# A change to a kernel

A Trainium2 kernel in Tile. Each change is traced through the code before it is run; then its result is given, and at the end why.

## The inputs

From the reference program:

~~~python
D_MODEL = 1024
BATCH = 1
SEQ = 1024
DEPTH = 2
N_MIXERS = 2
HG_HEADS = 8
HG_DK = D_MODEL // HG_HEADS
HG_DV = D_MODEL // HG_HEADS
HG_KDIM = HG_HEADS * HG_DK
HG_VDIM = HG_HEADS * HG_DV
HG_CHUNK = 64
N_HGRN = (DEPTH + 1) // 2
LRU_WIDTH = D_MODEL
LRU_BLOCKS = 4
LRU_BW = LRU_WIDTH // LRU_BLOCKS
CONV_WIDTH = 4
LRU_C = 8.0
N_LRU = DEPTH // 2
D_FF = ((8 * D_MODEL // 3 + 255) // 256) * 256
EPS = 1e-6
kernel_name = "hgrn2_rglru_interleaved_trunk"
_drawn_inputs = setup_inputs
def setup_inputs(seed: int = 0) -> dict:
    key = jax.random.key(seed)
    ks = jax.random.split(key, 24)
    f32 = jnp.float32
    D = D_MODEL
    def nrm(k, shape, fan_in):
        return jax.random.normal(k, shape, f32) * (fan_in ** -0.5)
    x = jax.random.normal(ks[0], (BATCH, SEQ, D), f32)
    norm_mix = 1.0 + 0.02 * jax.random.normal(ks[1], (DEPTH, D), f32)
    norm_ffn = 1.0 + 0.02 * jax.random.normal(ks[2], (DEPTH, D), f32)
    norm_final = 1.0 + 0.02 * jax.random.normal(ks[3], (D,), f32)
    hgrn_w_in = nrm(ks[4], (N_HGRN, D, 2 * HG_KDIM + 2 * HG_VDIM), D)
    hgrn_lb = 0.1 * jax.random.normal(ks[5], (N_HGRN + 1, HG_KDIM), f32)
    hgrn_norm = 1.0 + 0.02 * jax.random.normal(ks[6], (N_HGRN, HG_DV), f32)
    hgrn_w_out = nrm(ks[7], (N_HGRN, HG_VDIM, D), HG_VDIM)
    lru_w_in = nrm(ks[8], (N_LRU, D, 2 * LRU_WIDTH), D)
    lru_conv_w = nrm(ks[9], (N_LRU, CONV_WIDTH, LRU_WIDTH), CONV_WIDTH)
    lru_conv_b = 0.01 * jax.random.normal(ks[10], (N_LRU, LRU_WIDTH), f32)
    lru_wa = nrm(ks[11], (N_LRU, LRU_BLOCKS, LRU_BW, LRU_BW), LRU_BW)
    lru_ba = 0.01 * jax.random.normal(ks[12], (N_LRU, LRU_WIDTH), f32)
    lru_wx = nrm(ks[13], (N_LRU, LRU_BLOCKS, LRU_BW, LRU_BW), LRU_BW)
    lru_bx = 0.01 * jax.random.normal(ks[14], (N_LRU, LRU_WIDTH), f32)
    a0 = jax.random.uniform(ks[15], (N_LRU, LRU_WIDTH), f32, 0.9, 0.999)
    s = a0 ** (1.0 / LRU_C)
    lru_lambda = jnp.log(s) - jnp.log1p(-s)
    lru_w_out = nrm(ks[16], (N_LRU, LRU_WIDTH, D), LRU_WIDTH)
    ffn_w_in = nrm(ks[17], (DEPTH, D, 2 * D_FF), D)
    ffn_w_out = nrm(ks[18], (DEPTH, D_FF, D), D_FF)
    return {"x": x, "norm_mix": norm_mix, "norm_ffn": norm_ffn, "norm_final": norm_final,
            "hgrn_w_in": hgrn_w_in, "hgrn_lb": hgrn_lb, "hgrn_norm": hgrn_norm, "hgrn_w_out": hgrn_w_out,
            "lru_w_in": lru_w_in, "lru_conv_w": lru_conv_w, "lru_conv_b": lru_conv_b,
            "lru_wa": lru_wa, "lru_ba": lru_ba, "lru_wx": lru_wx, "lru_bx": lru_bx,
            "lru_lambda": lru_lambda, "lru_w_out": lru_w_out,
            "ffn_w_in": ffn_w_in, "ffn_w_out": ffn_w_out}
def setup_inputs(seed=0):
    import zlib
    import numpy as np
    out = dict(_drawn_inputs(seed))
    spreads = {}
    factors = {'norm_ffn': 2.933,
     'norm_final': 27.164,
     'hgrn_lb': 6.736,
     'hgrn_norm': 4.136,
     'lru_ba': 200.0,
     'lru_bx': 64.0,
     'lru_conv_b': 8.0,
     'lru_wa': 3.044}
    for name, (base, spread) in spreads.items():
        noise = np.random.default_rng([zlib.crc32(name.encode()), seed]).standard_normal(out[name].shape)
        drawn = base * np.exp(spread * noise) if base else spread * noise
        out[name] = __import__('jax').numpy.asarray(drawn.astype(out[name].dtype))
    for name, factor in factors.items():
        out[name] = (out[name] * factor).astype(out[name].dtype)
    return out
~~~

## The kernel

This version passes the check below.

~~~python
from contextlib import ExitStack
import concourse.bass as bass
import concourse.tile as tile
from concourse import mybir
from concourse.masks import make_identity
from concourse._compat import with_exitstack
F32 = mybir.dt.float32
F32R = mybir.dt.float32r
I32 = mybir.dt.int32
U8 = mybir.dt.uint8
AF = mybir.ActivationFunctionType
ALU = mybir.AluOpType
P = 128
H = 512
EPS = 1e-6
GELU_C = 0.7978845608028654
N_ST, N_BC, N_OUT = 7000.0, 3000.0, 1500.0
G_LV, G_PK, G_PU, G_PO, LAG = 1300.0, 1000.0, 1500.0, 5500.0, 1000.0
@with_exitstack
def tile_trunk(
    ctx: ExitStack,
    tc: tile.TileContext,
    x: bass.AP,
    norm_mix: bass.AP,
    norm_ffn: bass.AP,
    norm_final: bass.AP,
    hgrn_w_in: bass.AP,
    hgrn_lb: bass.AP,
    hgrn_norm: bass.AP,
    hgrn_w_out: bass.AP,
    lru_w_in: bass.AP,
    lru_conv_w: bass.AP,
    lru_conv_b: bass.AP,
    lru_wa: bass.AP,
    lru_ba: bass.AP,
    lru_wx: bass.AP,
    lru_bx: bass.AP,
    lru_lambda: bass.AP,
    lru_w_out: bass.AP,
    ffn_w_in: bass.AP,
    ffn_w_out: bass.AP,
    out: bass.AP,
    stop: int = 99,
):
    nc = tc.nc
    _, S, D = x.shape
    KT = D // P
    NHALF = S // H
    CPH = H // P
    DFF = ffn_w_out.shape[1]
    NH = hgrn_w_in.shape[2] // (4 * P)
    NB = lru_wa.shape[1]
    cp = ctx.enter_context(tc.tile_pool(name="const", bufs=1))
    sp = ctx.enter_context(tc.tile_pool(name="work", bufs=2))
    ps = ctx.enter_context(tc.tile_pool(name="psum", bufs=8, space=bass.MemoryType.PSUM))
    dp = ctx.enter_context(tc.tile_pool(name="spill", bufs=1, space=bass.MemoryType.DRAM))
    keep = tc.keep_in_program_order
    fix = [True]
    def ordered(f):
        def g(*args, **kwargs):
            ins = f(*args, **kwargs)
            return keep(ins) if fix[0] else ins
        return g
    tt = ordered(nc.vector.tensor_tensor)
    ts = ordered(nc.vector.tensor_scalar)
    stt = ordered(nc.vector.scalar_tensor_tensor)
    vcopy = ordered(nc.vector.tensor_copy)
    act = ordered(nc.scalar.activation)
    dma = ordered(nc.sync.dma_start)
    mm = nc.tensor.matmul
    BUFS = {"slab": 57, "raw": 3, "whi": 6, "wlo": 6, "F": 1}
    def t2k(tag, name, dtype=F32):
        return sp.tile([P, H], dtype, tag=tag, name=name, bufs=BUFS.get(tag, 2))
    def slab(name, dtype=F32):
        return t2k("slab", name, dtype)
    def psb(name):
        return ps.tile([P, H], F32, tag="p", name=name, bufs=8)
    def pe(ins):
        return keep(ins)
    ident = cp.tile([P, P], F32, name="ident")
    make_identity(nc, ident[:])
    ones = cp.tile([P, P], F32, name="ones")
    nc.vector.memset(ones[:], 1.0)
    identi = cp.tile([P, P], U8, name="identi")
    nc.vector.tensor_copy(identi[:], ident[:])
    masks = {}
    for m in (1, 2, 4, 8, 16, 32):
        mf = t2k("D", f"mf{m}")[:, :P]
        nc.gpsimd.memset(mf, 0.0)
        v = mf.rearrange("p (b h m) -> p b h m", h=2, m=m)[:, :, 1, :]
        nc.gpsimd.memset(v, 1.0)
        nb = P // (2 * m)
        nc.gpsimd.affine_select(
            out=v, in_=v, pattern=[[-2 * m, nb], [0, m]], compare_op=ALU.is_ge, fill=0.0, base=0, channel_multiplier=1
        )
        nc.gpsimd.affine_select(
            out=v, in_=v, pattern=[[2 * m, nb], [0, m]], compare_op=ALU.is_ge, fill=0.0, base=m - 1, channel_multiplier=-1
        )
        mi = cp.tile([P, P], U8, name=f"mask{m}")
        nc.gpsimd.tensor_copy(mi[:], mf)
        masks[m] = mi
    xT = [cp.tile([P, S], F32, name=f"xT{d}") for d in range(KT)]
    def half_of(d, half):
        return xT[d][:, half * H : (half + 1) * H]
    ss0 = [cp.tile([P, CPH, 2], F32, name=f"ss0_{half}") for half in range(NHALF)]
    xr = {}
    def load_x(half):
        for j in range(D // H):
            for i in range(CPH):
                t0 = half * H + i * P
                xr[half, i, j] = slab(f"xr{half}_{i}_{j}")
                dma(xr[half, i, j][:], x[0, t0 : t0 + P, j * H : (j + 1) * H])
    def turn_x(half, ds, copy):
        for d in ds:
            pt = psb(f"ptx{half}_{d}")
            dj = (d * P) % H
            for i in range(CPH):
                pe(nc.tensor.transpose(pt[:, i * P : (i + 1) * P], xr[half, i, d * P // H][:, dj : dj + P], ident[:]))
            copy(half_of(d, half), pt[:])
    def square_x(half, i, j):
        junk = t2k("A", f"junk{half}_{i}_{j}")
        act(junk[:], xr[half, i, j][:], AF.Square, accum_out=ss0[half][:, i, j : j + 1])
    def factors_x(half):
        st = sp.tile([P, CPH], F32, tag="st0", name=f"st0_{half}")
        tt(st[:], ss0[half][:, :, 0], ss0[half][:, :, 1], ALU.add)
        return rsqrt(f"n0{half}", st[:], 1.0 / D, CPH)
    def split(name, src, tag="slab", lo_engine=None):
        hi = t2k({"slab": "slab", "w": "whi"}[tag], f"hi_{name}", F32R)
        lo = t2k({"slab": "slab", "w": "wlo"}[tag], f"lo_{name}", F32R)
        act(hi[:], src, AF.Copy)
        (lo_engine.tensor_tensor if lo_engine else tt)(lo[:], src, hi[:], ALU.subtract)
        return hi, lo
    def load(name, src, shape):
        raw = sp.tile(shape, F32, tag="raw", name=f"raw_{name}", bufs=BUFS["raw"])
        dma(raw[:], src)
        return raw
    def w_cols(name, w, c0, tag="w"):
        raw = load(name, w[:, c0 : c0 + P].rearrange("(k p) f -> p k f", p=P), [P, KT, P])
        res = []
        for j in range(KT // 4):
            hi, lo = split(f"{name}_{j}", raw[:, 4 * j : 4 * j + 4, :].rearrange("p k f -> p (k f)"), tag)
            res += [(hi[:, k * P : (k + 1) * P], lo[:, k * P : (k + 1) * P]) for k in range(4)]
        return res
    def w_row(name, w, r):
        raw = load(name, w[r : r + P, :], [P, D])
        res = []
        for j in range(D // H):
            hi, lo = split(f"{name}_{j}", raw[:, j * H : (j + 1) * H], "w")
            res += [(hi[:, k * P : (k + 1) * P], lo[:, k * P : (k + 1) * P]) for k in range(4)]
        return res
    clock = [0.0]
    jobs, cores = [], []
    def step(c):
        try:
            c[1] = clock[0] + next(c[0])
        except StopIteration:
            (cores if c in cores else jobs).remove(c)
    def tick(ns):
        clock[0] += ns
        for c in jobs[:]:
            if c[1] <= clock[0]:
                step(c)
        for c in cores[:2]:
            if c[1] <= clock[0] and (c is cores[0] or cores[0][2]["tail"]):
                step(c)
    def start(gen):
        c = [gen, clock[0]]
        jobs.append(c)
        return c
    def finish(c):
        while c in jobs:
            step(c)
    def gemm(pt, ops, first=True, last=True, skip=False, ns=648):
        n = len(ops)
        for i, ((wh, wl), (xh, xl)) in enumerate(ops):
            st = (first and i == 0, last and i == n - 1)
            pe(mm(pt, wh, xh, start=st[0], stop=False, skip_group_check=skip))
            pe(mm(pt, wh, xl, start=False, stop=False, skip_group_check=skip))
            pe(mm(pt, wl, xh, start=False, stop=st[1], skip_group_check=skip))
            tick(ns)
    def rsqrt(name, src, scale, n):
        m = sp.tile([P, n], F32, tag="rs_m", name=f"rm_{name}")
        ts(m[:], src, scale, EPS, ALU.mult, ALU.add)
        yi = sp.tile([P, n], I32, tag="rs_i", name=f"ri_{name}")
        ts(yi[:], m[:].bitcast(I32), -0.5, 1597463007.0, ALU.mult, ALU.add)
        y = yi[:].bitcast(F32)
        for it in range(3):
            a = sp.tile([P, n], F32, tag="rs_a", name=f"ra_{name}_{it}")
            yn = sp.tile([P, n], F32, tag="rs_y", name=f"ry_{name}_{it}")
            tt(a[:], y, y, ALU.mult)
            stt(a[:], a[:], -0.5, m[:], ALU.mult, ALU.mult)
            stt(yn[:], a[:], 1.5, y, ALU.add, ALU.mult)
            y = yn[:]
        return y
    def norm_stats(name, half):
        acc = t2k("u", f"acc_{name}")
        act(acc[:], half_of(0, half), AF.Square)
        for d in range(1, KT):
            sq = t2k("A", f"sq_{name}_{d}")
            act(sq[:], half_of(d, half), AF.Square)
            tt(acc[:], acc[:], sq[:], ALU.add)
        yield N_ST
        st = psb(f"st_{name}")
        for i in range(CPH):
            pe(mm(st[:, i : i + 1], acc[:, i * P : (i + 1) * P], ones[:, 0:1], start=True, stop=True))
        return rsqrt(name, st[:, :CPH], 1.0 / D, CPH)
    def row_scale(name, rs):
        dg = sp.tile([P, CPH, P], F32, tag="slab", name=f"dg_{name}", bufs=BUFS["slab"])
        tt(
            dg[:],
            ident[:].unsqueeze(1).to_broadcast([P, CPH, P]),
            rs.unsqueeze(2).to_broadcast([P, CPH, P]),
            ALU.mult,
        )
        yield N_BC
        bc = psb(f"bc_{name}")
        for i in range(CPH):
            pe(mm(bc[:, i * P : (i + 1) * P], ones[:], dg[:, i, :], start=True, stop=True))
        return bc
    hn = {}
    def norm_half(name, wname, wi, half, rs=None):
        nm = f"{name}{half}"
        if rs is None:
            rs = yield from norm_stats(nm, half)
        bc = yield from row_scale(nm, rs)
        hn[half] = []
        for d in range(KT):
            h = slab(f"hf_{nm}_{d}")
            stt(h[:], half_of(d, half), pc(wname, wi * KT + d), bc[:], ALU.mult, ALU.mult)
            hi, lo = split(f"hn_{nm}_{d}", h[:], lo_engine=nc.gpsimd if d % 2 else None)
            hn[half].append((hi[:], lo[:]))
            yield 0.0
    sops = {}
    def norm_strassen(name, wname, wi, half):
        nm = f"{name}{half}"
        rs = yield from norm_stats(nm, half)
        bc = yield from row_scale(nm, rs)
        K2 = KT // 2
        def normed(d):
            h = slab(f"hs_{nm}_{d}")
            stt(h[:], half_of(d, half), pc(wname, wi * KT + d), bc[:], ALU.mult, ALU.mult)
            return h
        if half == 0:
            sops["f"] = []
            for d in range(KT):
                h = normed(d)
                sops["f"].append(h)
                key = "11" if d < K2 else "21"
                sops.setdefault(key, []).append(split(f"b_{nm}_{d}", h[:], lo_engine=nc.gpsimd if d % 2 else None))
            return
        b11, b21 = sops["f"][:K2], sops["f"][K2:]
        b12, b22, t3 = [], [], []
        sops["t2"] = []
        for j in range(K2):
            b12.append(normed(j))
            b22.append(normed(K2 + j))
            t = slab(f"t3_{nm}_{j}")
            tt(t[:], b22[j][:], b12[j][:], ALU.subtract)
            t3.append(t)
            t = slab(f"t2_{nm}_{j}")
            tt(t[:], t3[j][:], b11[j][:], ALU.add)
            sops["t2"].append(split(f"t2_{nm}_{j}", t[:], lo_engine=nc.gpsimd))
            tt(b11[j][:], b12[j][:], b11[j][:], ALU.subtract)
            tt(b21[j][:], t[:], b21[j][:], ALU.subtract)
        for k, v in (("t1", b11), ("t3", t3), ("t4", b21), ("22", b22)):
            sops[k] = [
                split(f"{k}_{nm}_{j}", v[j][:], lo_engine=nc.gpsimd if j % 3 == 1 else None) for j in range(K2)
            ]
    def hn_ops(ws, half):
        return list(zip(ws, hn[half]))
    def add_x(d, half, po):
        xs = half_of(d, half)
        tt(xs, xs, po[:], ALU.add)
    def lower_bounds():
        lbm, lb0, lb1, omlb = small("lbm"), small("lb0"), small("lb1"), small("omlb")
        tt(lbm[:], pcs("lb", 0, KT), pcs("lb", KT, KT), ALU.max)
        tt(lb0[:], pcs("lb", 0, KT), lbm[:], ALU.subtract)
        tt(lb1[:], pcs("lb", KT, KT), lbm[:], ALU.subtract)
        act(lb0[:], lb0[:], AF.Exp)
        act(lb1[:], lb1[:], AF.Exp)
        tt(lb0[:], lb0[:], lb1[:], ALU.add)
        nc.vector.reciprocal(lb0[:], lb0[:])
        tt(omlb[:], lb1[:], lb0[:], ALU.mult)
        return omlb
    def hgrn(norms, after):
        w_in, w_out = hgrn_w_in[0], hgrn_w_out[0]
        KD = NH * P
        omlb = lower_bounds()
        ats = [sp.tile([P, CPH, P], F32, tag="slab", name=f"at{i}", bufs=BUFS["slab"]) for i in range(2)]
        for a in ats:
            nc.gpsimd.memset(a[:], 0.0)
        n_at = [0]
        state = {}
        def core(h, half, hd, qt, ft, kt, gt, vt, sink, flags):
            nm = f"{h}_{half}"
            ct = lambda a, c: a[:, c * P : (c + 1) * P]
            at = ats[n_at[0] % 2]
            n_at[0] += 1
            lv = psb(f"lv0_{nm}")
            for c in range(CPH):
                pe(mm(ct(lv, c), ct(kt, c), ct(qt, c), start=True, stop=True))
            nc.vector.copy_predicated(
                at[:], identi[:].unsqueeze(1).to_broadcast([P, CPH, P]), lv[:].rearrange("p (c t) -> p c t", t=P)
            )
            qp = t2k("D", f"qp_{nm}")
            tt(qp[:], qt[:], ft[:], ALU.mult)
            yield G_LV
            Tt = t2k("F", f"T_{nm}")
            T, off, m = ft[:], 0, 1
            while m < P:
                lv = psb(f"lv{m}_{nm}")
                if m < 64:
                    for c in range(CPH):
                        pe(mm(ct(lv, c), ct(kt, c), ct(qp, c), start=True, stop=True))
                    sel = lambda a: a.rearrange("p c (b h m) -> p c b h m", h=2, m=m)[:, :, :, 1, :]
                    msk = masks[m][:].rearrange("p (b h m) -> p b h m", h=2, m=m)[:, :, 1, :]
                    msk = msk.unsqueeze(1).to_broadcast([P, CPH, P // (2 * m), m])
                else:
                    for c in range(CPH):
                        pe(
                            mm(
                                lv[0:64, c * 64 : (c + 1) * 64],
                                kt[:, c * P : c * P + 64],
                                qp[:, c * P + 64 : (c + 1) * P],
                                start=True,
                                stop=True,
                            )
                        )
                n2 = H // (2 * m)
                Tv = T.rearrange("p (n h) -> p n h", h=2)
                qv = qp[:].rearrange("p (n h m) -> p n h m", h=2, m=m)[:, :, 1, :]
                kv = kt[:].rearrange("p (n h m) -> p n h m", h=2, m=m)[:, :, 0, :]
                tt(kv, kv, Tv[:, :, 1:2].to_broadcast([P, n2, m]), ALU.mult)
                tt(qv, qv, Tv[:, :, 0:1].to_broadcast([P, n2, m]), ALU.mult)
                Tn = Tt[:, off : off + n2]
                off += n2
                tt(Tn, Tv[:, :, 0], Tv[:, :, 1], ALU.mult)
                if m < 64:
                    nc.vector.copy_predicated(sel(at[:]), msk, sel(lv[:].rearrange("p (c t) -> p c t", t=P)))
                else:
                    nc.scalar.copy(at[0:64, :, 64:P], lv[0:64, : CPH * 64].rearrange("p (c t) -> p c t", t=64))
                T, m = Tn, 2 * m
                yield G_LV
            pk = psb(f"pk_{nm}")
            for c in range(CPH):
                pe(nc.tensor.transpose(ct(pk, c), ct(kt, c), ident[:]))
            kT = slab(f"kT_{nm}")
            act(kT[:], pk[:], AF.Copy)
            yield G_PK
            pu = psb(f"pu_{nm}")
            vs = lambda c: vt[c // 2][:, (c % 2) * 2 * P + hd * P : (c % 2) * 2 * P + (hd + 1) * P]
            Ss = [state.get(h)]
            St = slab(f"S_{nm}")
            for c in range(CPH):
                pe(mm(ct(pu, c), ct(kT, c), vs(c), start=True, stop=True))
            for c in range(CPH):
                if half == NHALF - 1 and c == CPH - 1:
                    continue
                S1 = ct(St, c)
                if Ss[-1] is None:
                    nc.vector.tensor_copy(S1, ct(pu, c))
                else:
                    stt(S1, Ss[-1], T[:, c : c + 1], ct(pu, c), ALU.mult, ALU.add)
                Ss.append(S1)
            state[h] = Ss[-1]
            yield G_PU
            po = psb(f"po_{nm}")
            for c in range(CPH):
                pe(mm(ct(po, c), at[:, c, :], vs(c), start=True, stop=Ss[c] is None))
                if Ss[c] is not None:
                    pe(mm(ct(po, c), ct(qp, c), Ss[c], start=False, stop=True))
            sq = t2k("A", f"osq_{nm}")
            act(sq[:], po[:], AF.Square)
            ss = sp.tile([P, CPH], F32, tag="ss", name=f"ss_{nm}")
            nc.vector.tensor_reduce(
                ss[:], sq[:].rearrange("p (c v) -> p c v", v=P), mybir.AxisListType.X, ALU.add
            )
            rs = rsqrt(f"o{nm}", ss[:], 1.0 / P, CPH)
            on = slab(f"on_{nm}")
            tt(
                on[:].rearrange("p (c v) -> p c v", v=P),
                po[:].rearrange("p (c v) -> p c v", v=P),
                rs.unsqueeze(2).to_broadcast([P, CPH, P]),
                ALU.mult,
            )
            flags["tail"] = True
            yield G_PO
            pt = psb(f"pt_{nm}")
            for c in range(CPH):
                pe(nc.tensor.transpose(ct(pt, c), ct(on, c), ident[:]))
            og = t2k("B", f"og_{nm}")
            stt(og[:], pt[:], pc("hn", 0), gt[:], ALU.mult, ALU.mult)
            sink[half] = split(f"o{nm}", og[:])
        def silu_from(o, name, pt):
            sg = t2k("A", f"sg_{name}")
            act(sg[:], pt[:], AF.Sigmoid)
            tt(o[:], sg[:], pt[:], ALU.mult)
            return o
        def drain(n=0):
            while len(cores) > n:
                step(cores[0])
        def drain_tail(n=0):
            for c in cores[: max(len(cores) - n, 0)]:
                while c in cores and not c[2]["tail"]:
                    step(c)
        def value_weights(hp):
            c0 = 2 * KD + hp * 2 * P
            wv = []
            for j in range(2):
                raw = load(
                    f"v{hp}_{j}",
                    w_in[j * H : (j + 1) * H, c0 : c0 + 2 * P].rearrange("(k p) f -> p k f", p=P),
                    [P, KT // 2, 2 * P],
                )
                for i in range(2):
                    src = raw[:, 2 * i : 2 * i + 2, :].rearrange("p k f -> p (k f)")
                    hi, lo = split(f"v{hp}_{j}_{i}", src, "w", None if hp else nc.gpsimd)
                    wv += [(hi[:, k * 2 * P : (k + 1) * 2 * P], lo[:, k * 2 * P : (k + 1) * 2 * P]) for k in range(2)]
            return wv
        def values_start(wv, side):
            pvs = [psb(f"pv_0_0_{c2}") for c2 in range(CPH // 2)]
            for k in range(KT):
                side(k)
                (xh, xl), (wh, wl) = hn[0][k], wv[k]
                for c in range(CPH):
                    t = slice(c * P, (c + 1) * P)
                    o = pvs[c // 2][:, (c % 2) * 2 * P : (c % 2 + 1) * 2 * P]
                    pe(mm(o, xh[:, t], wh, start=k == 0 and c % 2 == 0, stop=False, skip_group_check=True))
                    pe(mm(o, xh[:, t], wl, start=False, stop=False, skip_group_check=True))
                    pe(mm(o, xl[:, t], wh, start=False, stop=k == KT - 1, skip_group_check=True))
            vt = []
            for c2 in range(CPH // 2):
                vt.append(slab(f"vt_0_0_{c2}"))
                act(vt[-1][:], pvs[c2][:], AF.Copy)
            return vt
        def values(hp, half, wv):
            vt = []
            for c2 in range(CPH // 2):
                pv = psb(f"pv_{hp}_{half}_{c2}")
                for cc in range(2):
                    t = slice((2 * c2 + cc) * P, (2 * c2 + cc + 1) * P)
                    ops = [((xh[:, t], xl[:, t]), w) for (xh, xl), w in zip(hn[half], wv)]
                    gemm(pv[:, cc * 2 * P : (cc + 1) * 2 * P], ops, ns=327)
                if c2 == 0 and hp:
                    drain_tail(1 - half)
                vt.append(slab(f"vt_{hp}_{half}_{c2}"))
                act(vt[-1][:], pv[:], AF.Copy)
            return vt
        def unit(h, half, hd, ws, vt, sink):
            wf, wq, wg = ws
            nm = f"{h}_{half}"
            pf = psb(f"pf_{nm}")
            gemm(pf[:], hn_ops(wf, half))
            drain_tail(1)
            kt = slab(f"k_{nm}")
            ft = t2k("E", f"f_{nm}")
            act(kt[:], pf[:], AF.Sigmoid, scale=-1.0)
            ts(kt[:], kt[:], omlb[:, h : h + 1], None, ALU.mult)
            ts(ft[:], kt[:], -1.0, 1.0, ALU.mult, ALU.add)
            pq = psb(f"pq_{nm}")
            gemm(pq[:], hn_ops(wq, half))
            qt = silu_from(t2k("B", f"q_{nm}"), f"q{nm}", pq)
            pg = psb(f"pg_{nm}")
            gemm(pg[:], hn_ops(wg, half))
            drain(1)
            gt = silu_from(slab(f"g_{nm}"), f"g{nm}", pg)
            flags = {"tail": False}
            cores.append([core(h, half, hd, qt, ft, kt, gt, vt, sink, flags), clock[0] + LAG, flags])
        def out_head(h, sink, ws, halves=range(NHALF)):
            for d in range(KT):
                for hf in halves:
                    while cores and hf not in sink:
                        step(cores[0])
                    po = psb(f"ho_{h}_{d}_{hf}")
                    gemm(po[:], [(ws[d], (sink[hf][0][:], sink[hf][1][:]))])
                    add_x(d, hf, po)
        def out_w(h):
            return w_row(f"ho{h}", w_out, h * P)
        todo = []
        for h in range(NH):
            hp, hd = h // 2, h % 2
            sink = {}
            if hd == 0:
                wv = value_weights(hp)
                if h == 0:
                    vts = [values_start(wv, norms[0])]
                    n1 = norms[1]()
                else:
                    vts = [values(hp, half, wv) for half in range(NHALF)]
            ws = [
                w_cols(f"{n}{h}", w_in, c0 + h * P, "slab" if h == 0 and c0 != KD else "w")
                for n, c0 in (("f", KD), ("q", 0), ("g", 3 * KD))
            ]
            fix[0] = False
            unit(h, 0, hd, ws, vts[0], sink)
            if h == 0:
                finish(n1)
                vts.append(values(hp, 1, wv))
            unit(h, 1, hd, ws, vts[1], sink)
            todo.append((h, sink))
            if 1 <= h < NH - 2:
                out_head(*todo[0], out_w(todo[0][0]))
                todo.pop(0)
        a, b, c = todo
        out_head(*a, out_w(a[0]))
        wb, wc = out_w(b[0]), out_w(c[0])
        out_head(*b, wb, [0])
        out_head(*c, wc, [0])
        n0 = start(after(0))
        out_head(*b, wb, [1])
        out_head(*c, wc, [1])
        drain()
        return [n0, start(after(1))]
    def decay_rates():
        sw, sden, ssq, sser = small("sw"), small("sden"), small("ssq"), small("sser")
        nhz, ncz = small("nhz"), small("ncz")
        lam = pcs("lam", 0, KT)
        keep(act(sw[:], lam, AF.Abs))
        act(sw[:], sw[:], AF.Exp, scale=-1.0)
        keep(ts(sden[:], sw[:], 2.0, None, ALU.add))
        nc.vector.reciprocal(sden[:], sden[:])
        tt(sw[:], sw[:], sden[:], ALU.mult)
        tt(ssq[:], sw[:], sw[:], ALU.mult)
        ts(sser[:], ssq[:], 1.0 / 17, 1.0 / 15, ALU.mult, ALU.add)
        for n in (13, 11, 9, 7, 5, 3, 1):
            tt(sser[:], sser[:], ssq[:], ALU.mult)
            ts(sser[:], sser[:], 1.0 / n, None, ALU.add)
        tt(sser[:], sser[:], sw[:], ALU.mult)
        ts(sw[:], lam, -1.0, 0.0, ALU.mult, ALU.max)
        stt(sw[:], sser[:], 2.0, sw[:], ALU.mult, ALU.add)
        ts(nhz[:], sw[:], 4.0, None, ALU.mult)
        ts(ncz[:], sw[:], -8.0, None, ALU.mult)
        return nhz, ncz
    def lru(norms, after):
        w_in, w_out = lru_w_in[0], lru_w_out[0]
        TB = lru_wa.shape[2] // P
        W = NB * TB * P
        tails, carry = {}, {}
        nhz, ncz = decay_rates()
        def conv_half(n, half, ws):
            res = []
            for i in range(TB):
                c = n * TB + i
                nm = f"{c}_{half}"
                pu = psb(f"pu_{nm}")
                gemm(pu[:], hn_ops(ws[i], half))
                uc = slab(f"uc_{nm}")
                ts(uc[:], pu[:], pc("cw", 3 * KT + c), pc("cb", c), ALU.mult, ALU.add)
                for s in (1, 2, 3):
                    w = pc("cw", (3 - s) * KT + c)
                    stt(uc[:, s:H], pu[:, 0 : H - s], w, uc[:, s:H], ALU.mult, ALU.add)
                    if half:
                        stt(uc[:, 0:s], tails[c][:, 3 - s : 3], w, uc[:, 0:s], ALU.mult, ALU.add)
                if half + 1 < NHALF:
                    tails[c] = sp.tile([P, 3], F32, tag="tail", name=f"tail_{nm}")
                    nc.vector.tensor_copy(tails[c][:], pu[:, H - 3 : H])
                res.append((uc, split(f"uc{nm}", uc[:])))
            return res
        def conv_w(n):
            return [w_cols(f"u{n * TB + i}", w_in, W + (n * TB + i) * P) for i in range(TB)]
        def gelu_w(c):
            return w_cols(f"y{c}", w_in, c * P)
        def gelu2(c, half, wy):
            nm = f"{c}_{half}"
            py = psb(f"py_{nm}")
            gemm(py[:], hn_ops(wy, half))
            y2 = slab(f"y2_{nm}")
            act(y2[:], py[:], AF.Square)
            ts(y2[:], y2[:], 0.044715, 1.0, ALU.mult, ALU.add)
            tt(y2[:], y2[:], py[:], ALU.mult)
            keep(act(y2[:], y2[:], AF.Tanh, scale=GELU_C))
            stt(y2[:], y2[:], 1.0, py[:], ALU.add, ALU.mult)
            return y2
        def recur(n, ucs, y2s):
            wab = []
            for gname, w in (("a", lru_wa[0]), ("x", lru_wx[0])):
                raw = load(f"{gname}{n}", w[n].rearrange("(k p) f -> p k f", p=P), [P, TB, TB * P])
                wab.append(split(f"{gname}{n}", raw[:].rearrange("p k f -> p (k f)"), "w"))
            res = {}
            for half in range(NHALF):
                gates, ths = [], []
                for i in range(TB):
                    c = n * TB + i
                    nm = f"{c}_{half}"
                    for gi, bname in enumerate(("ba", "bx")):
                        pg = psb(f"pg{gi}_{nm}")
                        wh, wl = wab[gi]
                        cols = [slice((k * TB + i) * P, (k * TB + i + 1) * P) for k in range(TB)]
                        us = [ucs[half][k][1] for k in range(TB)]
                        gemm(
                            pg[:],
                            [((wh[:, q], wl[:, q]), (u[0][:], u[1][:])) for q, u in zip(cols, us)],
                        )
                        g = t2k("E" if gi else "B", f"gt{gi}_{nm}")
                        keep(act(g[:], pg[:], AF.Sigmoid, bias=pc(bname, c)))
                        gates.append(g)
                for i in range(TB):
                    c = n * TB + i
                    ths.append(t2k("D", f"th_{c}_{half}"))
                    keep(act(ths[i][:], gates[2 * i][:], AF.Tanh, scale=nhz[:, c : c + 1]))
                for i in range(TB):
                    c = n * TB + i
                    r, th = gates[2 * i], ths[i]
                    keep(act(r[:], r[:], AF.Exp, scale=ncz[:, c : c + 1]))
                    stt(th[:], r[:], 1.0, th[:], ALU.add, ALU.mult)
                    ts(r[:], th[:], -1.0, 1.0, ALU.mult, ALU.add)
                    stt(th[:], r[:], 1.0, th[:], ALU.add, ALU.mult)
                for i in range(TB):
                    c = n * TB + i
                    nm = f"{c}_{half}"
                    r, ig, th = gates[2 * i], gates[2 * i + 1], ths[i]
                    uc, y2 = ucs[half][i][0], y2s[i, half]
                    keep(act(th[:], th[:], AF.Sqrt))
                    tt(ig[:], ig[:], uc[:], ALU.mult)
                    tt(th[:], th[:], ig[:], ALU.mult)
                    hs = t2k("A", f"hs_{nm}")
                    nc.vector.tensor_tensor_scan(
                        hs[:], r[:], th[:], carry[c][:] if half else 0.0, ALU.mult, ALU.add
                    )
                    if half + 1 < NHALF:
                        carry[c] = sp.tile([P, 1], F32, tag="carry", name=f"carry_{nm}")
                        nc.vector.tensor_copy(carry[c][:], hs[:, H - 1 : H])
                    stt(y2[:], hs[:], 0.5, y2[:], ALU.mult, ALU.mult)
                    res[i, half] = split(f"my{nm}", y2[:])
            return res
        def project(n, my, ws, halves=range(NHALF)):
            for d in range(KT):
                for hf in halves:
                    po = psb(f"po_l{n}_{d}_{hf}")
                    ms = [my[i, hf] for i in range(TB)]
                    gemm(po[:], [(w[d], (m[0][:], m[1][:])) for w, m in zip(ws, ms)])
                    add_x(d, hf, po)
        def project_w(n):
            return [w_row(f"lo{n}_{i}", w_out, (n * TB + i) * P) for i in range(TB)]
        finish(norms[0])
        prev = None
        for n in range(NB):
            wu = conv_w(n)
            ucs = [conv_half(n, 0, wu)]
            y2s = {}
            c0 = n * TB
            if n == 0:
                wy = gelu_w(c0)
                y2s[0, 0] = gelu2(c0, 0, wy)
                finish(norms[1])
                ucs.append(conv_half(n, 1, wu))
                y2s[0, 1] = gelu2(c0, 1, wy)
            else:
                ucs.append(conv_half(n, 1, wu))
                if n < NB - 1:
                    project(n - 1, prev, project_w(n - 1))
            for i in range(1 if n == 0 else 0, TB):
                wy = gelu_w(c0 + i)
                for half in range(NHALF):
                    y2s[i, half] = gelu2(c0 + i, half, wy)
            my = recur(n, ucs, y2s)
            if n == NB - 1:
                project(n - 1, prev, project_w(n - 1))
            prev = my
        ws = project_w(NB - 1)
        project(NB - 1, prev, ws, [0])
        n0 = start(after(0))
        project(NB - 1, prev, ws, [1])
        return [n0, start(after(1))]
    def ffn(l, norms, after):
        w_in, w_out = ffn_w_in[l], ffn_w_out[l]
        NF = DFF // P
        K2 = KT // 2
        hd = [dp.tile([P, S], F32, name=f"hd{l}_{f}") for f in range(NF)]
        flat = lambda r, j: r[:, K2 * j : K2 * (j + 1), :].rearrange("p k f -> p (k f)")
        add = nc.gpsimd.tensor_tensor
        def product(pt, name, src, op, first=True):
            hi, lo = split(name, src, "w")
            ks = [slice(k * P, (k + 1) * P) for k in range(K2)]
            ops = [((hi[:, k], lo[:, k]), (o[0][:], o[1][:])) for k, o in zip(ks, sops[op])]
            gemm(pt[:], ops, first, True, True)
        def begin(f):
            nm = f"{l}_{f}"
            rg = load(f"fg{nm}", w_in[:, f * P : (f + 1) * P].rearrange("(k p) f -> p k f", p=P), [P, KT, P])
            pa, pb = psb(f"pa_{nm}"), psb(f"pb_{nm}")
            product(pa, f"a11_{nm}", flat(rg, 0), "11")
            product(pb, f"a12_{nm}", flat(rg, 1), "21")
            c11 = t2k("A", f"c11_{nm}")
            act(c11[:], pa[:], AF.Copy)
            tt(c11[:], c11[:], pb[:], ALU.add)
            act(c11[:], c11[:], AF.Silu)
            return rg, pa, c11
        def rest(f, rg, pa, c11):
            nm = f"{l}_{f}"
            ru = load(
                f"fu{nm}", w_in[:, DFF + f * P : DFF + (f + 1) * P].rearrange("(k p) f -> p k f", p=P), [P, KT, P]
            )
            a11, a12, a21, a22 = flat(rg, 0), flat(rg, 1), flat(ru, 0), flat(ru, 1)
            s1, s2, s3 = t2k("D", f"s1_{nm}"), t2k("E", f"s2_{nm}"), t2k("F", f"s3_{nm}")
            add(s1[:], a21, a22, ALU.add)
            add(s2[:], s1[:], a11, ALU.subtract)
            add(s3[:], a11, a21, ALU.subtract)
            pc_, pd = psb(f"pc_{nm}"), psb(f"pd_{nm}")
            product(pa, f"s2_{nm}", s2[:], "t2", False)
            u2 = t2k("B", f"u2_{nm}")
            act(u2[:], pa[:], AF.Copy)
            product(pc_, f"s1_{nm}", s1[:], "t1")
            add(s2[:], a12, s2[:], ALU.subtract)
            product(pa, f"s3_{nm}", s3[:], "t3", False)
            u3 = t2k("u", f"u3_{nm}")
            act(u3[:], pa[:], AF.Copy)
            c22 = t2k("u", f"c22_{nm}")
            tt(c22[:], u3[:], pc_[:], ALU.add)
            product(pd, f"a22_{nm}", a22, "t4")
            tt(u3[:], u3[:], pd[:], ALU.subtract)
            tt(c11[:], c11[:], u3[:], ALU.mult)
            nc.sync.dma_start(hd[f][:, 0:H], c11[:])
            product(pc_, f"s4_{nm}", s2[:], "22", False)
            tt(u2[:], u2[:], pc_[:], ALU.add)
            act(u2[:], u2[:], AF.Silu)
            tt(u2[:], u2[:], c22[:], ALU.mult)
            nc.sync.dma_start(hd[f][:, H:S], u2[:])
        NJ, DG = NF // 2, KT // 2
        sub, plus = ALU.subtract, ALU.add
        ht = {}
        def h_tile(f, half):
            ht[f, half] = slab(f"ht{l}_{f}_{half}")
            keep(nc.sync.dma_start(ht[f, half][:], hd[f][:, half * H : (half + 1) * H]))
            return ht[f, half][:]
        def w_part(name, f, cols=None):
            if cols is None:
                raw = sp.tile([P, D], F32, tag="raw", name=f"raw_{name}", bufs=BUFS["raw"])
            else:
                raw = slab(f"raw_{name}")
            src = w_out[f * P : (f + 1) * P, :]
            keep(nc.sync.dma_start(raw[:], src if cols is None else src[:, cols * H : (cols + 1) * H]))
            return raw
        def pair(name, wsrc, xsrc):
            w = split(f"w{name}", wsrc, "w")
            return w, split(f"x{name}", xsrc)
        def mul(pt, ops, first=False, tiles=range(DG)):
            (wh, wl), (xh, xl) = ops
            for i in tiles:
                q = slice(i * P, (i + 1) * P)
                gemm(pt[i][:], [((wh[:, q], wl[:, q]), (xh[:], xl[:]))], first, True, True)
        def loads(r, j):
            nm = f"{l}_{r}_{j}"
            top, bot = 2 * j, 2 * j + 1
            if r == 0:
                return w_part(f"a11{nm}", top, 0), h_tile(top, 1), w_part(f"a12{nm}", bot, 0), h_tile(bot, 1)
            if r == 1:
                return w_part(f"at{nm}", top), w_part(f"a22{nm}", bot, 1), h_tile(top, 0), h_tile(bot, 0)
            if r == 2:
                return w_part(f"at{nm}", top), w_part(f"ab{nm}", bot)
            return (w_part(f"a22{nm}", bot, 1),)
        def items(r, j, ld):
            nm = f"{l}_{r}_{j}"
            top, bot = 2 * j, 2 * j + 1
            if r == 0:
                return pair(f"1{nm}", ld[0][:], ld[1]), pair(f"2{nm}", ld[2][:], ld[3])
            if r == 3:
                return pair(f"4{nm}", ld[0][:], ht[bot, 1][:]), None
            a11, a21 = ld[0][:, :H], ld[0][:, H:]
            s1, s2 = t2k("D", f"ds1{nm}"), t2k("E", f"ds2{nm}")
            if r == 1:
                a22 = ld[1][:]
                b11, b21, b12, b22 = ht[top, 1][:], ht[bot, 1][:], ld[2], ld[3]
                keep(add(s1[:], a21, a22, plus))
                keep(add(s2[:], s1[:], a11, sub))
                t2 = t2k("A", f"dt2{nm}")
                tt(b11, b12, b11, sub)
                tt(t2[:], b22, b11, sub)
                tt(b21, b21, t2[:], sub)
                return pair(f"6{nm}", s2[:], t2[:]), pair(f"5{nm}", s1[:], b11)
            a12, a22 = ld[1][:, :H], ld[1][:, H:]
            b12, b22 = ht[top, 0][:], ht[bot, 0][:]
            keep(add(s1[:], a11, a21, sub))
            keep(add(s2[:], a22, s1[:], sub))
            keep(add(s2[:], a12, s2[:], sub))
            tt(b12, b22, b12, sub)
            return pair(f"7{nm}", s1[:], b12), pair(f"3{nm}", s2[:], b22)
        def close_a(r):
            for i in range(DG):
                d, half = [(i, 1), (i, 0), (DG + i, 0), (DG + i, 1)][r]
                add_x(d, half, pa[i])
        def close_b(r):
            for i in range(DG):
                d, half = [(i, 1), (DG + i, 0), (i, 0)][r]
                add_x(d, half, pb[i])
        seq = [(r, j) for r in range(4) for j in range(NJ)]
        lds, its = {}, {}
        def ahead(n, n_ld):
            for m in range(n_ld + 1):
                if n + m < len(seq) and n + m not in lds:
                    lds[n + m] = loads(*seq[n + m])
            if n < len(seq):
                its[n] = items(*seq[n], lds[n])
        finish(norms[0])
        b0 = begin(0)
        b1 = begin(1)
        finish(norms[1])
        rest(0, *b0)
        rest(1, *b1)
        for f in range(2, NF - 1):
            rest(f, *begin(f))
        b0 = begin(NF - 1)
        for n in range(2):
            lds[n] = loads(*seq[n])
        rest(NF - 1, *b0)
        sops.clear()
        pa, pb = [[psb(f"p{n}_{l}_{i}") for i in range(DG)] for n in "ab"]
        res = []
        late = None
        ahead(0, 1)
        for n, (r, j) in enumerate(seq):
            ahead(n + 1, 1)
            ia, ib = its.pop(n)
            mul(pa, ia, n == 0)
            if late:
                rb, jb, ops = late
                mul(pb, ops, rb < 2 and jb == 0)
                if jb == NJ - 1:
                    close_b(rb)
                    if rb == 2:
                        res.append(start(after(0)))
            late = ib and (r, j, ib)
            if j == NJ - 1:
                close_a(r)
        return res + [start(after(1))]
    def final_half(half):
        stats = norm_stats(f"fin{half}", half)
        d0 = next(stats)
        for d in range(KT):
            ts(half_of(d, half), half_of(d, half), pc("fin", d), None, ALU.mult)
        yield d0
        try:
            next(stats)
        except StopIteration as e:
            rs = e.value
        for i in range(CPH):
            t0 = half * H + i * P
            ot = sp.tile([P, D], F32, tag="raw", name=f"ot{half}_{i}", bufs=BUFS["raw"])
            for g in range(KT // 4):
                pt = psb(f"ptf{half}_{i}_{g}")
                for j in range(4):
                    pe(nc.tensor.transpose(pt[:, j * P : (j + 1) * P], xT[4 * g + j][:, t0 : t0 + P], ident[:]))
                if g % 2:
                    ts(ot[:, g * H : (g + 1) * H], pt[:], rs[:, i : i + 1], None, ALU.mult)
                else:
                    act(ot[:, g * H : (g + 1) * H], pt[:], AF.Copy, scale=rs[:, i : i + 1])
            nc.sync.dma_start(out[0, t0 : t0 + P, :], ot[:])
            yield N_OUT
    def dump():
        for d in range(KT):
            nc.sync.dma_start(out[0, d * P : (d + 1) * P, :], xT[d][:])
    def nothing():
        return
        yield
    phases = [
        (hgrn, lambda hf: norm_strassen("n1", "ffn", 0, hf)),
        (lambda n, ah: ffn(0, n, ah), lambda hf: norm_half("n2", "mix", 1, hf)),
        (lru, lambda hf: norm_strassen("n3", "ffn", 1, hf)),
        (lambda n, ah: ffn(1, n, ah), final_half),
    ]
    load_x(0)
    vecs = [
        ("mix", norm_mix.rearrange("l (k p) -> (l k) p", p=P)),
        ("ffn", norm_ffn.rearrange("l (k p) -> (l k) p", p=P)),
        ("fin", norm_final.rearrange("(k p) -> k p", p=P)),
        ("lb", hgrn_lb.rearrange("l (k p) -> (l k) p", p=P)),
        ("hn", hgrn_norm.rearrange("l (k p) -> (l k) p", p=P)),
        ("cw", lru_conv_w.rearrange("j l (k p) -> (j l k) p", p=P)),
        ("cb", lru_conv_b.rearrange("l (k p) -> (l k) p", p=P)),
        ("ba", lru_ba.rearrange("l (k p) -> (l k) p", p=P)),
        ("bx", lru_bx.rearrange("l (k p) -> (l k) p", p=P)),
        ("lam", lru_lambda.rearrange("l (k p) -> (l k) p", p=P)),
    ]
    rows = t2k("F", "rows")[:, :P]
    nrows = sum(v.shape[0] for _, v in vecs)
    col = {}
    r0 = 0
    for name, v in vecs:
        dma(rows[r0 : r0 + v.shape[0], :], v)
        col[name] = r0
        r0 += v.shape[0]
    for j in range(D // H):
        for i in range(CPH):
            square_x(0, i, j)
    turn_x(0, range(KT // 2), vcopy)
    turn_x(0, range(KT // 2, KT), lambda o, i: act(o, i, AF.Copy))
    rs0 = factors_x(0)
    prm_ps = psb("prm_ps")
    pe(nc.tensor.transpose(prm_ps[:, :nrows], rows[:nrows, :], ident[:nrows, :nrows]))
    prm = cp.tile([P, P], F32, name="prm")
    vcopy(prm[:, :nrows], prm_ps[:, :nrows])
    def pc(name, i):
        return prm[:, col[name] + i : col[name] + i + 1]
    def pcs(name, i, n):
        return prm[:, col[name] + i : col[name] + i + n]
    def small(name, n=KT):
        return cp.tile([P, n], F32, name=name)
    norm0 = norm_half("n0", "mix", 0, 0, rs0)
    next(norm0)
    def first_half(k):
        if k == 0:
            load_x(1)
        next(norm0, None)
        square_x(1, k % CPH, k // CPH)
    def second_half():
        def job():
            for d in range(KT):
                turn_x(1, [d], vcopy if d % 2 else lambda o, i: act(o, i, AF.Copy))
                yield 0.0
            yield from norm_half("n0", "mix", 0, 1, factors_x(1))
        return start(job())
    norms = [first_half, second_half]
    for i, (ph, ah) in enumerate(phases):
        if i == stop:
            dump()
            return
        norms = ph(norms, ah if i + 1 != stop else (lambda hf: nothing()))
    for n in norms:
        finish(n)
_INS = [
    "x", "norm_mix", "norm_ffn", "norm_final", "hgrn_w_in", "hgrn_lb", "hgrn_norm", "hgrn_w_out",
    "lru_w_in", "lru_conv_w", "lru_conv_b", "lru_wa", "lru_ba", "lru_wx", "lru_bx", "lru_lambda",
    "lru_w_out", "ffn_w_in", "ffn_w_out",
]
_OUTS = [((1, 1024, 1024), "float32")]
def kernel(**inputs):
    import numpy as _np
    import concourse.bacc as _bacc
    import concourse.tile as _tile
    from concourse import mybir as _mybir
    from concourse.bass_utils import run_bass_kernel_spmd as _run
    nc = _bacc.Bacc("TRN2", target_bir_lowering=False, num_devices=1)
    arrays, args = {}, []
    for name in _INS:
        a = _np.ascontiguousarray(inputs[name])
        arrays[f"in_{name}_dram"] = a
        args.append(nc.dram_tensor(f"in_{name}_dram", a.shape, _mybir.dt.from_np(a.dtype), kind="ExternalInput").ap())
    for i, (shape, dtype) in enumerate(_OUTS):
        dt = _mybir.dt.from_np(_np.dtype(dtype))
        args.append(nc.dram_tensor(f"out_{i}_dram", shape, dt, kind="ExternalOutput").ap())
    with _tile.TileContext(nc) as tc:
        tile_trunk(tc, *args)
    r = _run(nc, [arrays], core_ids=[0])
    return r.results[0]["out_0_dram"]
~~~

## The check

Each version is built for the chip and then run in the instruction-level simulator with its race detector on. The run must end, and the outputs must be finite and agree with the reference within bounds. A version can fail by a data race, a semaphore race, a deadlock, NaN or inf, wrong values, a read of memory that it has not written, or a refusal by the build. The simulator fills memory that was never written with NaN and refuses most reads of bytes that still belong to an earlier tile. Tile gives a tile its slot at its first write; tiles of one tag take their slots in the order in which the code first writes them, while other ready work may be reordered; a deadlock over slots is found when the kernel is built. The race detector takes semaphore waits and drains, with what follows from them, as order. Queue order serves between TensorE's matmuls and transposes, except in the row-tile case below; on another engine it does not order a compute instruction's write after an earlier compute instruction's read, whatever the distance. It also counts as data races, when nothing orders them, two engines on one PSUM bank and 32-partition quadrant, reads included; two matmuls from different row tiles of one tiling mode into one bank and quadrant; and two Pool instructions in which different Q7 cores both read or both write the same 16 partitions, the cores being counted from each operand's start partition. A wait on an engine's compute instruction covers its earlier compute instructions. Most reads of SBUF or PSUM bytes last written under another tensor's name are refused, padding included.

## Change 1, to the kernel above

~~~diff
--- before.py
+++ after.py
@@ -14,7 +14,7 @@
 H = 512
 EPS = 1e-6
 GELU_C = 0.7978845608028654
-N_ST, N_BC, N_OUT = 7000.0, 3000.0, 1500.0
+N_SQ, N_BC, N_OUT = 1400.0, 3000.0, 1500.0
 G_LV, G_PK, G_PU, G_PO, LAG = 1300.0, 1000.0, 1500.0, 5500.0, 1000.0
 @with_exitstack
 def tile_trunk(
@@ -68,7 +68,7 @@
     act = ordered(nc.scalar.activation)
     dma = ordered(nc.sync.dma_start)
     mm = nc.tensor.matmul
-    BUFS = {"slab": 57, "raw": 3, "whi": 6, "wlo": 6, "F": 1}
+    BUFS = {"slab": 57, "raw": 3, "whi": 6, "wlo": 5, "F": 1, "sq": 1}
     def t2k(tag, name, dtype=F32):
         return sp.tile([P, H], dtype, tag=tag, name=name, bufs=BUFS.get(tag, 2))
     def slab(name, dtype=F32):
@@ -134,18 +134,18 @@
         raw = sp.tile(shape, F32, tag="raw", name=f"raw_{name}", bufs=BUFS["raw"])
         dma(raw[:], src)
         return raw
-    def w_cols(name, w, c0, tag="w"):
+    def w_cols(name, w, c0, tag="w", lo_engine=None):
         raw = load(name, w[:, c0 : c0 + P].rearrange("(k p) f -> p k f", p=P), [P, KT, P])
         res = []
         for j in range(KT // 4):
-            hi, lo = split(f"{name}_{j}", raw[:, 4 * j : 4 * j + 4, :].rearrange("p k f -> p (k f)"), tag)
+            hi, lo = split(f"{name}_{j}", raw[:, 4 * j : 4 * j + 4, :].rearrange("p k f -> p (k f)"), tag, lo_engine)
             res += [(hi[:, k * P : (k + 1) * P], lo[:, k * P : (k + 1) * P]) for k in range(4)]
         return res
-    def w_row(name, w, r):
+    def w_row(name, w, r, lo_engine=None, tag="w"):
         raw = load(name, w[r : r + P, :], [P, D])
         res = []
         for j in range(D // H):
-            hi, lo = split(f"{name}_{j}", raw[:, j * H : (j + 1) * H], "w")
+            hi, lo = split(f"{name}_{j}", raw[:, j * H : (j + 1) * H], tag, lo_engine)
             res += [(hi[:, k * P : (k + 1) * P], lo[:, k * P : (k + 1) * P]) for k in range(4)]
         return res
     clock = [0.0]
@@ -193,16 +193,23 @@
             y = yn[:]
         return y
     def norm_stats(name, half):
-        acc = t2k("u", f"acc_{name}")
-        act(acc[:], half_of(0, half), AF.Square)
-        for d in range(1, KT):
-            sq = t2k("A", f"sq_{name}_{d}")
+        st = psb(f"st_{name}")
+        for d in range(KT):
+            sq = t2k("sq", f"sq_{name}_{d}")
             act(sq[:], half_of(d, half), AF.Square)
-            tt(acc[:], acc[:], sq[:], ALU.add)
-        yield N_ST
-        st = psb(f"st_{name}")
-        for i in range(CPH):
-            pe(mm(st[:, i : i + 1], acc[:, i * P : (i + 1) * P], ones[:, 0:1], start=True, stop=True))
+            yield N_SQ
+            for i in range(CPH):
+                first = d == 0 and i == 0
+                pe(
+                    mm(
+                        st[:, i : i + 1],
+                        sq[:, i * P : (i + 1) * P],
+                        ones[:, 0:1],
+                        start=first,
+                        stop=d == KT - 1,
+                        skip_group_check=True,
+                    )
+                )
         return rsqrt(name, st[:, :CPH], 1.0 / D, CPH)
     def row_scale(name, rs):
         dg = sp.tile([P, CPH, P], F32, tag="slab", name=f"dg_{name}", bufs=BUFS["slab"])
@@ -557,9 +564,9 @@
                 res.append((uc, split(f"uc{nm}", uc[:])))
             return res
         def conv_w(n):
-            return [w_cols(f"u{n * TB + i}", w_in, W + (n * TB + i) * P) for i in range(TB)]
+            return [w_cols(f"u{n * TB + i}", w_in, W + (n * TB + i) * P, "w", nc.gpsimd) for i in range(TB)]
         def gelu_w(c):
-            return w_cols(f"y{c}", w_in, c * P)
+            return w_cols(f"y{c}", w_in, c * P, "w", nc.gpsimd)
         def gelu2(c, half, wy):
             nm = f"{c}_{half}"
             py = psb(f"py_{nm}")
@@ -575,7 +582,7 @@
             wab = []
             for gname, w in (("a", lru_wa[0]), ("x", lru_wx[0])):
                 raw = load(f"{gname}{n}", w[n].rearrange("(k p) f -> p k f", p=P), [P, TB, TB * P])
-                wab.append(split(f"{gname}{n}", raw[:].rearrange("p k f -> p (k f)"), "w"))
+                wab.append(split(f"{gname}{n}", raw[:].rearrange("p k f -> p (k f)"), "w", nc.gpsimd))
             res = {}
             for half in range(NHALF):
                 gates, ths = [], []
@@ -627,11 +634,11 @@
             for d in range(KT):
                 for hf in halves:
                     po = psb(f"po_l{n}_{d}_{hf}")
-                    ms = [my[i, hf] for i in range(TB)]
+                    ms = [my[i, hf] for i in range(len(ws))]
                     gemm(po[:], [(w[d], (m[0][:], m[1][:])) for w, m in zip(ws, ms)])
                     add_x(d, hf, po)
-        def project_w(n):
-            return [w_row(f"lo{n}_{i}", w_out, (n * TB + i) * P) for i in range(TB)]
+        def project_w(n, tag="w"):
+            return [w_row(f"lo{n}_{i}", w_out, (n * TB + i) * P, nc.gpsimd, tag) for i in range(TB)]
         finish(norms[0])
         prev = None
         for n in range(NB):
@@ -647,20 +654,27 @@
                 y2s[0, 1] = gelu2(c0, 1, wy)
             else:
                 ucs.append(conv_half(n, 1, wu))
+                wy = gelu_w(c0)
+                for half in range(NHALF):
+                    y2s[0, half] = gelu2(c0, half, wy)
                 if n < NB - 1:
-                    project(n - 1, prev, project_w(n - 1))
-            for i in range(1 if n == 0 else 0, TB):
+                    ws = project_w(n - 1)
+                    project(n - 1, prev, ws, [0])
+                    project(n - 1, prev, ws, [1])
+            for i in range(1, TB):
                 wy = gelu_w(c0 + i)
                 for half in range(NHALF):
                     y2s[i, half] = gelu2(c0 + i, half, wy)
+            if n == NB - 1:
+                wl = project_w(n, "slab")
             my = recur(n, ucs, y2s)
-            if n == NB - 1:
-                project(n - 1, prev, project_w(n - 1))
-            prev = my
-        ws = project_w(NB - 1)
-        project(NB - 1, prev, ws, [0])
+            if n < NB - 1:
+                prev = my
+        ws = project_w(NB - 2)
+        project(NB - 2, prev, ws, [0])
+        project(NB - 1, my, wl, [0])
         n0 = start(after(0))
-        project(NB - 1, prev, ws, [1])
+        project(NB - 1, {**prev, **{(TB + i, hf): m for (i, hf), m in my.items()}}, ws + wl, [1])
         return [n0, start(after(1))]
     def ffn(l, norms, after):
         w_in, w_out = ffn_w_in[l], ffn_w_out[l]
@@ -823,15 +837,9 @@
                 close_a(r)
         return res + [start(after(1))]
     def final_half(half):
-        stats = norm_stats(f"fin{half}", half)
-        d0 = next(stats)
+        rs = yield from norm_stats(f"fin{half}", half)
         for d in range(KT):
             ts(half_of(d, half), half_of(d, half), pc("fin", d), None, ALU.mult)
-        yield d0
-        try:
-            next(stats)
-        except StopIteration as e:
-            rs = e.value
         for i in range(CPH):
             t0 = half * H + i * P
             ot = sp.tile([P, D], F32, tag="raw", name=f"ot{half}_{i}", bufs=BUFS["raw"])
~~~

### Trace

**Step 1. The hunks, in order.**
- Constants: `N_ST` goes and `N_SQ = 1400.0` comes in.
- `BUFS`: `"wlo"` goes from 6 to 5, and a tag `"sq"` with one slot appears. `"whi"` stays 6.
- `w_cols` and `w_row` gain `lo_engine`, and `w_row` also gains `tag`.
- `norm_stats`: the running sum `acc` (tag `u`) goes. Eight `sq` tiles feed eight rounds of matmuls into one PSUM tile `st`.
- `conv_w`, `gelu_w`, `recur`, `project_w`: low parts are subtracted on `nc.gpsimd`.
- `project`: `range(len(ws))` replaces `range(TB)`.
- The lru loop: gelu of channel `c0` moves ahead of the projection, `wl` is put in slabs, and blocks 2 and 3 are projected at the end, merged for half 1.
- `final_half`: `yield from norm_stats` replaces the manual stepping.

**Step 2. Constants.** Is `N_ST` still read anywhere? Its only use was `yield N_ST`, which the diff removes. `N_SQ` is read in the new loop. No name is left dangling.

**Step 3. `wlo` at 5 slots: how many low tiles are live at once?** `split(..., "w")` takes one `whi` and one `wlo` tile, each [128, 512].

First trip in `hgrn`, h=0, hp=0. `value_weights(0)` loops j in 0..1 and i in 0..1, so it makes 4 splits and 4 `wlo` tiles. `values_start(wv, norms[0])` reads them for half 0. They are read again by `vts.append(values(hp, 1, wv))`, which the code places after `unit(h, 0, hd, ws, vts[0], sink)`. All four therefore stay live through `unit(0, 0)`.

Next comes `ws`. The tag is `"slab" if h == 0 and c0 != KD else "w"`. For `f`, c0 = KD, so the tag is `"w"`. `w_cols` loops `range(KT // 4)` = 2, giving 2 more `wlo` tiles. `q` and `g` go to slabs. The live count is 4 + 2 = 6.

With five slots, `v0_0_0`, `v0_0_1`, `v0_1_0`, `v0_1_1` and `f0_0` hold them all. The low part of `f0_1` has no slot.

**Step 4. Can a slot come free before `f0_1` is needed?** `unit(0, 0)` runs `gemm(pf[:], hn_ops(wf, half))`. Its k = 4..7 operands come from `f0_1`; the third product, `mm(pt, wl, xh, ...)`, reads that low tile. This matmul goes through `pe(...)`, that is `keep(ins)`, so TensorE instructions keep the order of the code.

A slot is released only by the last reader of one of the five holders:
- The four value tiles are last read by `values(0, 1, wv)`, whose matmuls are also wrapped in `pe` and come after all of `unit(0, 0)`.
- `f0_0` is last read in `unit(0, 1)`, later still.

So the low write of `f0_1` waits for matmuls that stand behind a matmul waiting for that write. Setting `fix[0] = False` does not help, because `pe` calls `keep` without looking at `fix`. This is a cycle.

**Step 5. Is the count right, given that the passing version has 6?** A middle trip tests it. At h=1 all three of f, q and g have tag `"w"`: 3 × 2 = 6 low tiles. `unit(1, 0)` reads f, q, g and then `unit(1, 1)` reads f, q, g again, so none is released until the second unit's f product, which is behind the first unit's g product. Six is exactly the need, and five closes a second cycle on the second low tile of `g1`.

In the lru at n=0, `wu` holds 4 low tiles until `conv_half(n, 1, wu)`, and `gelu_w(c0)` adds 2 read by `gelu2(c0, 0, wy)` before that: again 6. At h=7 the count is 6 once more. The number 6 was therefore tight rather than spare. `whi` needs the same six and still has them.

**Step 6. `norm_stats` accumulation.** Does one `start` serve four columns? At d=0, i=0 the start clears the bits of the whole bank over all four quadrants, as the Trainium skill's page on PSUM states. Columns 1 to 3 then find clear bits and overwrite; d=1..7 add. `st` has its own bank while alive, so no other group's start touches it. Values are sound.

**Step 7. The one-slot tag `sq`.** Can two jobs hold it at once? Within one job the matmuls on `sq` d precede the activation of d+1. `after(1)` is started by appending only, and the next phase calls `finish(norms[0])` before any `tick`, so the second job's first square follows the first job's last matmul. `second_half` passes `rs` and skips `norm_stats`. One slot suffices.

**Step 8. `lo_engine` on Pool.** `raw` and `hi` lie in SBUF, so the operands are legal for Pool. `recur` and `project_w` pass matching argument positions.

**Step 9. lru reordering.** For NB=4, `project` runs for block 0 at n=1 and for block 1 at n=2. At n=3 `prev` stays block 2's results and `my` is block 3's. The merged dictionary gives keys 0, 1 from `prev` and 2, 3 from `my`, matching `ws + wl`. Half 0 receives both blocks before `start(after(0))`. No block is lost or doubled.

Slabs at n=3 before `wl`: 32 normed, 12 conv, 4 gelu, 8 from `prev`, 56 in all. `wl` adds 8 only after the last reads of `hn`, which are earlier in TensorE order. This fits 57.

**Step 10. `final_half`.** The scaling of `xT` now follows every square in code order, and Tile tracks that write after read. This is sound.

**Step 11. Weighing.** The arithmetic of the norm and of the projections holds. The reduction of `wlo` does not: the first head keeps six low tiles live between `value_weights(0)` and `values(0, 1, wv)`, and the kept TensorE order prevents any release. The cycle does not depend on timing and is met first in `hgrn` at h=0, with others behind it at h=1 and in the lru. The forecast is a deadlock over slots found at build.

Verdict before the run: it deadlocks (chance of passing: 3 in 100).

### Result

The version deadlocked.

~~~text
DeadlockException: Deadlock detected!
Tile raw_f1_1033 (needed by I-1034, InstDMACopy from kernel.py::61) is waiting for a slot of tag 'raw' of pool 'work' (bufs=3); all of that tag's slots are held by raw_f0_468, raw_g0_488, raw_q0_478.
Tile lo_f0_1_475 (needed by I-477, InstTensorTensor from kernel.py::61) is waiting for a slot of tag 'wlo' of pool 'work' (bufs=5); all of that tag's slots are held by lo_f0_0_471, lo_v0_0_0_264, lo_v0_0_1_268, lo_v0_1_0_274, lo_v0_1_1_278.
If the tiles on a line above must be live at the same time, raise bufs= for their tag or give some of them another tag.
  line 948, in kernel: with _tile.TileContext(nc) as tc:
~~~

## Trying a fix

Steps 3 and 4 found it: lo_f0_1_475 waits for tag wlo, bufs=5, held by the four lo_v0 tiles and lo_f0_0_471. The raw line, raw_f1_1033 behind raw_f0_468, follows from it. The sixth slot must return, and the sq slot's 2 KiB must come from elsewhere.

~~~diff
--- before.py
+++ after.py
@@ -69,5 +69,5 @@
     dma = ordered(nc.sync.dma_start)
     mm = nc.tensor.matmul
-    BUFS = {"slab": 57, "raw": 3, "whi": 6, "wlo": 5, "F": 1, "sq": 1}
+    BUFS = {"slab": 57, "raw": 3, "whi": 6, "wlo": 6, "F": 1}
     def t2k(tag, name, dtype=F32):
         return sp.tile([P, H], dtype, tag=tag, name=name, bufs=BUFS.get(tag, 2))
@@ -196,5 +196,5 @@
         st = psb(f"st_{name}")
         for d in range(KT):
-            sq = t2k("sq", f"sq_{name}_{d}")
+            sq = t2k("u", f"sq_{name}_{d}")
             act(sq[:], half_of(d, half), AF.Square)
             yield N_SQ
~~~

Six wlo slots meet the counts of steps 3 and 5. The squares take tag u, which acc left; its other users, u3 and c22 in rest, come only after finish(norms[1]). Dropping sq keeps the SBUF total at that of the passing version, about 207 KiB by count. Remaining risks are the wl slabs, which need hn slots released by earlier matmuls, and st holding one PSUM bank across yields; both counts fit. Chance of passing: 89 in 100.

The patched version passed the check.

The pass confirms that the sixth `wlo` slot removes the deadlock and that the squares run in tag `u`; the patched version was not run on a chip. It cures the fault with no order added. It gives up the smaller `wlo` and the separate `sq` tag, and keeps the rest of the change. That the 2 KiB "must come from elsewhere" rests on a count: no run tried six `wlo` slots beside `sq`.

## Why change 1 failed

The deciding rule comes from the code and the message: tiles live at the same time need that many slots, and a slot whose last reader stands, in kept TensorE order, behind the instruction that awaits it cannot come free. Before the change, a pool entry exactly as large as the need protected these lines. Nothing in the arithmetic was at fault.

On a chip. The build stops while the instructions are being ordered, so no program exists and nothing reaches a chip.

The trace in hindsight. The forecast was right. Step 3 decided it with "The live count is 4 + 2 = 6", and step 4 gave the reason that no slot is released, the order kept by `pe`. Both hold.

The further cycles that step 5 names, at h = 1 and in the lru at n = 0, were not seen apart in the failing version; each needs six, and the patched version has six. Its pass settles in the simulator the accumulation of step 6 and the lru order of step 9. The single `sq` slot of step 7 stays untested, since the patched version takes the squares from tag `u`, which has two slots.

To carry over. When a change takes a slot from a tag, count the tiles of that tag live together at each place, including those held for a later second half, and check whether kept order, here that of TensorE, puts their last readers behind the instruction that needs the next slot.
